# A change to a kernel

A Trainium2 kernel in Tile. Each change is traced through the code before it is run; then its result is given, and at the end why.

## The inputs

From the reference program:

~~~python
D_MODEL = 1024
BATCH = 1
SEQ = 256
DEPTH = 2
CTX_LEN = 256
GRID_W = 64
EPS = 1e-6
A_WIDTH = D_MODEL // 4
A_HEADS = 4
A_HEAD_DIM = A_WIDTH // A_HEADS
CHUNK = 128
B_WIDTH = D_MODEL // 2
B_HEADS = 4
B_V_DIM = B_WIDTH // B_HEADS
B_QK_DIM = B_V_DIM // 2
ROPE_AXIS_DIM = B_QK_DIM // 2
ROPE_THETA = 10000.0
Q_BLOCK = 128
C_WIDTH = D_MODEL // 4
C_CONV = 31
MIX_WIDTH = A_WIDTH + B_WIDTH + C_WIDTH
QK_COLS = B_HEADS * 2 * B_QK_DIM
COL_A = 0
COL_Q = COL_A + 2 * A_WIDTH
COL_K = COL_Q + QK_COLS
COL_V = COL_K + QK_COLS
COL_C = COL_V + B_WIDTH
IN_COLS = COL_C + 2 * C_WIDTH
D_FF = ((8 * D_MODEL // 3 + 127) // 128) * 128
FFN_CONV = 3
F32 = jnp.float32
CHUNK_2 = 64
HEAD_DIM = 64
ROT_DIM = HEAD_DIM // 4
ROPE_THETA_2 = 500000.0
N_HEADS_A = 6
N_HEADS_B = 5
N_HEADS_C = 5
WIDTH_A = N_HEADS_A * HEAD_DIM
WIDTH_B = N_HEADS_B * HEAD_DIM
WIDTH_C = N_HEADS_C * HEAD_DIM
MIX_WIDTH_2 = WIDTH_A + WIDTH_B + WIDTH_C
IDX_HEADS = 8
IDX_DIM = 64
TOPK_MAX = 256
def setup_inputs(seed=0):
    out = dict(first_inputs(seed))
    for name, value in second_inputs(seed + 1).items():
        if name != "x":
            out[name + "_2"] = value
    return out
def setup_inputs(seed=0):
    import zlib
    import numpy as np
    out = dict(_drawn_inputs(seed))
    spreads = {}
    factors = {'ln_v_g': 3.315,
     'ln_v_b': 7.24,
     'b_s': 7.297,
     'q_norm_g': 5.54,
     'k_norm_g': 5.204,
     'conv_b': 8.0,
     'ln_c_g': 4.159,
     'ln_c_b': 8.0,
     'ffn_conv_b': 4.86,
     'ada_b_2': 5.612,
     'norm1_g_2': 5.146,
     'rel_bias_2': 4.992,
     'norm2_g_2': 3.903}
    for name, (base, spread) in spreads.items():
        noise = np.random.default_rng([zlib.crc32(name.encode()), seed]).standard_normal(out[name].shape)
        drawn = base * np.exp(spread * noise) if base else spread * noise
        out[name] = __import__('jax').numpy.asarray(drawn.astype(out[name].dtype))
    for name, factor in factors.items():
        out[name] = (out[name] * factor).astype(out[name].dtype)
    return out
~~~

## The kernel

This version passes the check below. Parts that the changes do not touch are left out, as marked.

~~~python
import math
from contextlib import ExitStack, contextmanager
import numpy as np
import concourse.bass as bass
import concourse.tile as tile
from concourse import mybir
F32 = mybir.dt.float32
F32R = mybir.dt.float32r
I32 = mybir.dt.int32
AF = mybir.ActivationFunctionType
ALU = mybir.AluOpType
AX = mybir.AxisListType
PSUM = bass.MemoryType.PSUM
D = 1024
NC = 8
DFF = 2816
EPS = 1e-6
NEG = -1e30
GELU_C = math.sqrt(2.0 / math.pi)
GROUPS = ((0, 8), (8, 8), (16, 6))
TMQ_W = (256, 256, 80, 256, 256, 256)
TMV_W = (256, 256, 256, 256)
# ... lines 23 to 35 left out
CM1_N = _o
CP2 = {}
_o = 0
for _n, _w in (("b_mod", 48), ("n1", 8), ("n2", 8), ("bfm", 34)):
    CP2[_n] = (_o, _o + _w)
    _o += _w
CP2_N = _o
C0_N = 128 + 128 + 128 + 8
C1_N = 512 + 384
INV1 = np.asarray([1065353216, 1058010522, 1050798235, 1043732615, 1036831949, 1030116803, 1023510242, 1016180025,
                   1008981770, 1001931932, 995049015, 988353832, 981668463, 974350870, 967166815, 960132947],
                  np.uint32).view(np.float32)
INV2 = np.asarray([0x3F800000, 0x3E4693AF, 0x3D1A08C8, 0x3BEEF74E, 0x3AB95D22, 0x398FC8F8, 0x385F10C4, 0x372D07A7],
                  np.uint32).view(np.float32)
LATE_CONV = 600
ORDER = {0: "q0 k0 v0 q1 s k1 s v1 s c0 s c1 t s a0 s a1 f s g f f f s f f n f f f f".split(),
         1: "q0 k0 v0 q1 s k1 s v1 c0 s c1 t a0 a1 s g n".split()}
FILL_MIX, FILL_OUT, FILL_DOWN = 0, {("a", 0): 2, ("a", 1): 2, ("b", 0): 2, ("b", 1): 2}, 2
FILL_PAIR0 = (0, 1, 1, 1, 1, 0, 0, 0, 0, 0, 0)
DOTS = {("a", 0): [(("a", 1), f) for f in range(48)],
        ("a", 1): [(("b", 0), f) for f in range(12, 44)],
        ("b", 0): [(("b", 1), f) for f in range(4, 44)]}
WI = "q0 k0 v0 q1 k1 v1 c0 c1 a0 a1".split()
DOT_PAIR = {("a", 0): 5, ("a", 1): 4, ("b", 0): 4}
class Kern:
    def __init__(self, nc, tc, A, out, dbg=None):
        self.nc, self.tc, self.A, self.out = nc, tc, A, out
        self.dbg = dbg or {}
        self.uid = 0
    def nm(self, s):
        self.uid += 1
        return f"{s}_{self.uid}"
    def T(self, pool, shape, tag, dt=F32, bufs=None):
        kw = {} if bufs is None else {"bufs": bufs}
        return pool.tile(shape, dt, tag=tag, name=self.nm(tag), **kw)
    def P(self, tag):
        return self.ps[tag].tile([128, 512], F32, tag=tag, name=self.nm("ps" + tag))
    def probe(self, name, ap):
        if name in self.dbg:
            self.nc.sync.dma_start(self.dbg[name], ap)
    def act(self, out, in_, func, **kw):
        self.nc.scalar.activation(out, in_, func, **kw)
    def ts(self, out, in0, s1, s2=None, op0=ALU.mult, op1=None):
        if s2 is None:
            self.nc.vector.tensor_scalar(out, in0, s1, None, op0=op0)
        else:
            self.nc.vector.tensor_scalar(out, in0, s1, s2, op0=op0, op1=op1)
    def tt(self, out, a, b, op):
        self.nc.vector.tensor_tensor(out, a, b, op=op)
    def stt(self, out, in0, s, in1, op0, op1):
        self.nc.vector.scalar_tensor_tensor(out, in0, s, in1, op0=op0, op1=op1)
    def mm(self, out, lhsT, rhs, start, stop):
        self.nc.tensor.matmul(out, lhsT, rhs, start=start, stop=stop)
    def tr(self, out, in_):
        self.nc.tensor.transpose(out, in_, self.ident[:])
    @contextmanager
    def late(self, by):
        p = self.tc.cur_priority
        self.tc.cur_priority = p + by
        yield
        self.tc.cur_priority = p + (self.tc.cur_priority - p - by)
    def rsqrt(self, x, n, pool=False):
        y = self.T(self.small, [128, n], f"rs_y{n}")
        a = self.T(self.small, [128, n], f"rs_a{n}")
        t = self.T(self.small, [128, n], f"rs_t{n}")
        self.ts(y[:].bitcast(I32), x.bitcast(I32), -0.5, float(0x5F3759DF), ALU.mult, ALU.add)
        if pool:
            g = self.nc.gpsimd
            g.tensor_scalar(t[:], x, -0.5, None, op0=ALU.mult)
            for _ in range(3):
                g.tensor_tensor(a[:], y[:], y[:], op=ALU.mult)
                g.tensor_tensor(a[:], a[:], t[:], op=ALU.mult)
                g.tensor_scalar(a[:], a[:], 1.5, None, op0=ALU.add)
                g.tensor_tensor(y[:], y[:], a[:], op=ALU.mult)
            return y
        self.ts(t[:], x, -0.5)
        for _ in range(3):
            self.tt(a[:], y[:], y[:], ALU.mult)
            self.tt(a[:], a[:], t[:], ALU.mult)
            self.stt(y[:], a[:], 1.5, y[:], ALU.add, ALU.mult)
        return y
    def load_units(self, n):
        while self.loaded < min(n, self.wend):
            src, kc, w, kind = self.wlist[self.loaded]
            pieces, o = [], 0
            shapes = [(kc, 128)] * (w // 128) if kind == "c" else [(4, w)] * (kc // 4)
            for nk, nw in shapes:
                raw = self.T(self.rawp, [128, nk, nw], "raw")
# ... lines 124 to 126 left out
                if kind not in ("c", "k"):
                    pieces.append(raw)
                    continue
                hi = self.T(self.hlp, [128, nk, nw], "whi", F32R)
                lo = self.T(self.hlp, [128, nk, nw], "wlo", F32R)
                hv, lv = hi[:].rearrange("p k w -> p (k w)"), lo[:].rearrange("p k w -> p (k w)")
                self.act(hv, rv, AF.Copy)
                self.tt(lv, rv, hv.bitcast(F32), ALU.subtract)
                pieces.append((hi, lo))
            self.units.append((pieces, kc))
            self.loaded += 1
    def unit(self, mod=False):
        i = self.used
        assert (self.wlist[i][3] not in ("c", "k")) == mod, (i, self.wlist[i][3])
        self.load_units(i + 1 + self.ahead)
        self.used += 1
        u = self.units[i]
        self.units[i] = None
        return u
    def mm_fm(self, ps, unit, c0, rhs, kcs=None, parts=None, order=None, first=True, last=True):
        pieces, kc = unit
        hi, lo = pieces[c0 // 128]
        lst = []
        for k in range(kc):
            if kcs is not None and k not in kcs:
                continue
            rows = slice(0, 128) if parts is None or k not in parts else parts[k]
            lst.append((hi[rows, k, :], lo[rows, k, :], *rhs(k, rows)))
        if order is not None:
            lst = [lst[i] for i in order]
        n = len(lst)
        for i, (wh, wl, rh, rl) in enumerate(lst):
            self.mm(ps, wh, rh, first and i == 0, False)
            self.mm(ps, wh, rl, False, False)
            self.mm(ps, wl, rh, False, last and i == n - 1)
    def mm_tm(self, ps, unit, lhs):
        pieces, kc = unit
        for k in range(kc):
            hi, lo = pieces[k // 4]
            hh, hl = lhs(k)
            self.mm(ps, hh, hi[:, k % 4, :], k == 0, False)
            self.mm(ps, hl, hi[:, k % 4, :], False, False)
            self.mm(ps, hh, lo[:, k % 4, :], False, k == kc - 1)
    def mod_calc(self, key, u, halves, tag="md"):
        _, stat, modT, cp = self.mods[key]
        ps = self.P(tag)
# ... lines 173 to 183 left out
        self.tt(m, m, cp[0][:, b0:b0 + 2].unsqueeze(2).to_broadcast([128, 2, 2]), ALU.add)
    def dots(self, n):
        dotq, cond, pool = self.dot_of
        for _ in range(min(n, len(dotq))):
            key, f = dotq.pop(0)
            _, _, modT, cp = self.mods[key]
            w = self.T(pool, [128, D], "dw", bufs=2)
            self.nc.sync.dma_start(w[:], self.A["wmt"][2 * (key[0] == "b") + key[1] - 1, f])
            ss = (0, 1) if key[0] == "a" and f < 16 else (0,)
            for s in ss:
                j = w if s == ss[-1] else self.T(pool, [128, D], "dw", bufs=2)
                self.nc.vector.tensor_tensor_reduce(j[:], w[:], cond[2 if key[0] == "b" else s][:], 1.0, 0.0, ALU.mult,
                                                    ALU.add, accum_out=modT[:, f, s:s + 1])
            b = cp[0][:, cp[1] + f:cp[1] + f + 1]
            self.ts(modT[:, f, 0:len(ss)], modT[:, f, 0:len(ss)], b, op0=ALU.add)
    def fill(self, n):
        for _ in range(n):
            if self.used < len(self.wlist) and self.wlist[self.used][3] not in ("c", "k"):
                key, u = self.wlist[self.used][3]
                self.mod_calc(key, u, self.unit(mod=True)[0])
    def sq_add(self, s, c):
        x = self.x[s][:, c, :]
        if c == 0:
            self.acc[s] = self.T(self.tmp, [128, 256], "acc", bufs=2)
            self.act(self.acc[s][:], x, AF.Square)
        else:
            sq = self.T(self.tmp, [128, 256], "t1")
            self.act(sq[:], x, AF.Square)
            self.tt(self.acc[s][:], self.acc[s][:], sq[:], ALU.add)
    def norm_rb(self, s):
        acc = self.acc[s]
        ps = self.P("tp")
        for b in range(2):
            self.mm(ps[:, b:b + 1], acc[:, 128 * b:128 * b + 128], self.ones[:, 0:1], True, True)
        t = self.T(self.small, [128, 2], "nst")
        self.ts(t[:], ps[:, 0:2], 1.0 / D, EPS, ALU.mult, ALU.add)
        r = self.rsqrt(t[:], 2)
        dg = self.T(self.tmp, [128, 2, 128], "t1")
        for b in range(2):
            self.ts(dg[:, b, :], self.ident[:], r[:, b:b + 1])
        pb = self.P("tp")
        self.mm(pb[:, 0:256], self.ones[:], dg[:].rearrange("p b t -> p (b t)"), True, True)
        return pb
    def norm(self, streams, key, gcol, sh, sc, h, step=8):
        modT = self.mods[key][2]
        cp = self.mods[key][3][0]
        pbs = [self.rb.pop(s, None) or self.norm_rb(s) for s in streams]
        a = {s: self.T(self.small, [128, 8], "nA") for s in streams}
        for c in range(NC):
            for i, s in enumerate(streams):
                if c % step == 0:
                    self.stt(a[s][:, c:c + step], modT[:, 8 * sc + c:8 * sc + c + step, s], 1.0,
                             cp[:, gcol + c:gcol + c + step], ALU.add, ALU.mult)
                u = self.T(self.tmp, [128, 256], "t1")
                hi = h[:, c, 0, 256 * i:256 * i + 256]
                lo = h[:, c, 1, 256 * i:256 * i + 256]
                shc = modT[:, 8 * sh + c, s:s + 1]
                self.stt(u[:], self.x[s][:, c, :], a[s][:, c:c + 1], pbs[i][:, 0:256], ALU.mult, ALU.mult)
                self.act(hi, u[:], AF.Identity, bias=shc)
                self.stt(lo, u[:], shc, hi.bitcast(F32), ALU.add, ALU.subtract)
    def resid(self, ps, streams, key, g, m):
        modT = self.mods[key][2]
        for i, s in enumerate(streams):
            x = self.x[s][:, m, :]
            self.stt(x, ps[:, 256 * i:256 * i + 256], modT[:, 8 * g + m, s:s + 1], x, ALU.mult, ALU.add)
    def split(self, hi, lo, src, scale):
        self.act(hi, src, AF.Copy, scale=scale)
        self.stt(lo, src, scale, hi.bitcast(F32), ALU.mult, ALU.subtract)
    def layer1(self, l):
        nc, tc = self.nc, self.tc
        key = ("a", l)
        last = l == 1
        streams = (0,) if last else (0, 1)
        T = 256 * len(streams)
        lam_init = 0.8 - 0.6 * math.exp(-0.3 * l)
        cp = self.cp[key]
        W = lambda n: slice(*CP1[n])
        M = lambda n: slice(*CM1[n])
        h = self.T(self.hp, [128, 8, 2, 512], "h", F32R)
        self.norm((0, 1), key, CP1["n1"][0], 0, 1, h, step=2 if l == 0 else 8)
        if l == 0:
            self.probe("h0", h[:].bitcast(F32))
        with ExitStack() as es:
            mp = es.enter_context(tc.tile_pool(name=f"mix{l}", bufs=1))
            t2 = es.enter_context(tc.tile_pool(name=f"mixt{l}", bufs=1))
            w2 = lambda n=512: self.T(t2, [128, n], "w2", bufs=self.nw2)
            wE = lambda: self.T(t2, [128, 512], "wE", bufs=self.nwE)
            mixA = self.T(mp, [128, 2, 2, T], "mixA", F32R)
            mixB, mixC = {}, []
            cm = self.T(mp, [128, 256], "cm")
            nc.scalar.dma_start(cm[:], self.A["cm1"][l, :, 0:256])
            cma = self.T(mp, [128, CM1_N - 512], "cma")
            nc.scalar.dma_start(cma[:], self.A["cm1"][l, :, 512:CM1_N])
            MA = lambda n: slice(CM1[n][0] - 512, CM1[n][1] - 512)
            lam = self.T(self.small, [128, 4], "lam")
            lt = w2()
# ... lines 280 to 283 left out
            self.act(lam[:, 2:4], lam[:, 0:2], AF.Exp)
            self.tt(lam[:, 0:1], lam[:, 2:3], lam[:, 3:4], ALU.subtract)
            self.ts(lam[:, 1:2], lam[:, 0:1], lam_init, -1.0, ALU.add, ALU.mult)
            gl = self.T(self.small, [128, 1], "gl")
# ... lines 288 to 308 left out
            def conv_in(c):
                u = self.unit()
                pa, pg = self.P("mm"), self.P("mm")
                self.mm_fm(pa[:, 0:T], u, 0, fm)
                self.mm_fm(pg[:, 0:T], u, 128, fm)
                th = w2()
                self.act(th[:, 0:T], pg[:, 0:T], AF.Tanh, scale=0.5)
                self.stt(cbuf[:, c, :, 15:271], th[:, 0:T].rearrange("p (s t) -> p s t", s=nS), 1.0,
                         pa[:, 0:T].rearrange("p (s t) -> p s t", s=nS), ALU.add, ALU.mult)
# ... lines 318 to 320 left out
            def qk(w, u0, npair, dst):
                u = self.unit()
                for pr in range(npair):
# ... lines 324 to 335 left out
                    self.tt(qn[:].rearrange("p (g d) -> p g d", d=64), qs[:].rearrange("p (g d) -> p g d", d=64),
                            r[:].unsqueeze(2).to_broadcast([128, 8, 64]), ALU.mult)
                    qr, sc = qn, qkg[:, 0:1] if w == "q" else qkg[:, 1:2]
                    if pr == 0:
                        qr, sc = w2(), -0.125 if w == "q" else 1.0
                        q4 = qn[:].rearrange("p (b g d) -> p b g d", b=2, d=64)
                        m2 = sq
# ... lines 343 to 358 left out
            def vproj(u0):
                if not Vt:
                    Vt.append(self.T(mp, [128, 4, 512], "V"))
                V = Vt[0]
                u = self.unit()
                for pr in range(2):
                    ps = self.P("mm")
                    for b in range(2):
                        self.mm_tm(ps[:, 256 * b:256 * b + 256], u, tmb(2 * pr + b))
                    self.act(V[:, 2 * pr:2 * pr + 2, 256 * u0:256 * u0 + 256],
                             ps[:].rearrange("p (b d) -> p b d", b=2), AF.Copy)
            def attn(u0, qb):
# ... lines 371 to 375 left out
                V = Vt[0]
                for i in range(2):
                    hd = 2 * u0 + i
                    E = []
# ... lines 380 to 420 left out
            def gelu2(dst, ps):
                t = w2()
                th = w2()
                n = dst.shape[-1]
                self.act(t[:, 0:n], ps, AF.Square, scale=math.sqrt(0.044715))
                self.stt(t[:, 0:n], t[:, 0:n], 1.0, ps, ALU.add, ALU.mult)
                self.act(th[:, 0:n], t[:, 0:n], AF.Tanh, scale=GELU_C)
                self.stt(dst, th[:, 0:n], 1.0, ps, ALU.add, ALU.mult)
# ... lines 429 to 449 left out
            def gm_u():
                u2 = gm["u"] = self.T(mp, [128, 2, T], "u2")
                u = self.unit()
                for c in range(2):
                    ps = self.P("mm")
                    self.mm_fm(ps[:, 0:T], u, 128 * c, fm)
                    gelu2(u2[:, c, :], ps[:, 0:T])
            wsv = cma[:, MA("ws")].rearrange("p (h t) -> p h t", h=4)
            bsv = cma[:, MA("bs")].rearrange("p (c t) -> p c t", c=2)
            def gate():
# ... lines 460 to 467 left out
                for c in range(2):
# ... lines 469 to 478 left out
                    self.stt(gb[:, 0:T], gb[:, 0:T], 0.5, u2[:, c, :], ALU.mult, ALU.mult)
                    self.split(mixA[:, c, 0, :], mixA[:, c, 1, :], gb[:, 0:T], 1.0)
            cyb = []
            def conv_taps():
                cy = self.T(mp, [128, 2, T], "cy")
                cyb.append(cy)
                for k in range(31):
                    for c in range(2):
                        yv = cy[:, c, :].rearrange("p (s t) -> p s t", s=nS)
                        iv = cbuf[:, c, :, k:k + 256]
                        if k == 0:
                            bias = cp[:, CP1["cb"][0] + c:CP1["cb"][0] + c + 1]
                            self.ts(yv, iv, cw[:, c, 0:1], bias, ALU.mult, ALU.add)
                        else:
                            self.stt(yv, iv, cw[:, c, k:k + 1], yv, ALU.mult, ALU.add)
            def conv_norm():
# ... lines 495 to 497 left out
                for pr in range(nS):
# ... lines 499 to 511 left out
                    for b in range(2):
                        self.ts(cn[:, 2 * pr + b, :], ps[:, 256 * b:256 * b + 256], mv[:, b, 0:1], r[:, b:b + 1],
                                ALU.subtract, ALU.mult)
                for c in range(2):
                    ps = self.P("tp")
# ... lines 517 to 522 left out
                    self.stt(z[:, 0:T], th[:, 0:T], 1.0, z[:, 0:T], ALU.add, ALU.mult)
                    self.split(mixC[0][:, c, 0, :], mixC[0][:, c, 1, :], z[:, 0:T], 0.5)
            todo = [(u0, qb) for u0 in range(2) for qb in range(2 * nS)]
            before = []
            def step():
                cur = attn(*todo.pop(0))
                if before:
                    attn_fin(*before.pop())
                before.append(cur)
            for w in ORDER[l]:
                if w[0] in "qk":
                    qk(w[0], int(w[1]), nS if w[0] == "q" else 2, qT if w[0] == "q" else kT)
                elif w[0] == "v":
                    vproj(int(w[1]))
                elif w[0] == "c":
                    conv_in(int(w[1]))
                elif w == "t":
                    with self.late(LATE_CONV):
                        conv_taps()
                elif w == "f":
                    self.fill(1)
                else:
                    {"s": step, "a0": gm_v, "a1": gm_u, "g": gate, "n": conv_norm}[w]()
            attn_fin(*before.pop())
            assert not todo
            if l == 0:
                self.probe("qT", qT[:])
                self.probe("kT", kT[:])
                self.probe("V", Vt[0][:])
            mk = {0: (mixA, 0), 1: (mixA, 1), 2: (mixB[0], 0), 3: (mixB[0], 1), 4: (mixB[1], 0), 5: (mixB[1], 1),
                  6: (mixC[0], 0), 7: (mixC[0], 1)}
            mx = lambda k, rows: tuple(mk[k][0][rows, mk[k][1], j, :] for j in range(2))
            for q in range(4):
                u = self.unit()
                for i in range(2):
                    m = 2 * q + i
                    ps = self.P("mm")
                    self.mm_fm(ps[:, 0:T], u, 128 * i, mx, order=(0, 1, 6, 7, 2, 3, 4, 5))
                    self.resid(ps, streams, key, 2, m)
                    for s in streams:
                        self.sq_add(s, m)
        self.fill(FILL_OUT[key])
        if l == 0:
            self.probe("xmid", self.x[0][:])
            self.probe("xcmid", self.x[1][:])
        self.ffn(key, streams, CP1["n2"][0], conv=True)
    def ffn(self, key, streams, gcol, conv):
        nc, tc = self.nc, self.tc
        nS = len(streams)
        T = 256 * nS
        cp = self.cp[key]
        h = self.T(self.hp, [128, 8, 2, T], "h", F32R)
        self.norm(streams, key, gcol, 3, 4, h)
        fm = lambda k, rows: (h[rows, k, 0, :], h[rows, k, 1, :])
        with ExitStack() as es:
            fp = es.enter_context(tc.tile_pool(name=self.nm("ffn"), bufs=1))
            w2 = lambda: self.T(fp, [128, T], "w2", bufs=self.nf2)
            hids = {}
            dotq = list(DOTS.get(key, ()))
            cond = {}
            self.dot_of = (dotq, cond, fp)
            def dot_prep():
                for i in sorted({2 if k[0] == "b" else i for k, _ in dotq for i in range(2)}):
                    cr = self.T(fp, [128, D], "dw", bufs=2)
                    ct = cond[i] = self.T(fp, [128, D], f"ct{i}")
                    nc.scalar.dma_start(cr[:], self.A["crep"][:, i, :])
                    self.act(ct[:], cr[:], AF.Tanh, scale=0.5)
                    self.stt(ct[:], ct[:], 1.0, cr[:], ALU.add, ALU.mult)
                    self.act(ct[:], ct[:], AF.Copy, scale=0.5)
            def pairs(g):
                c0, n = GROUPS[g]
                if nS == 2:
                    hid, p0 = self.T(fp, [128, n, 2, T], "hid", F32R, bufs=2), 0
                else:
                    hid, p0 = hids[0] if hids else self.T(fp, [128, 22, 2, T], "hid", F32R), c0
                hids[g] = hid
                for p in range(n // 2):
                    ug = self.unit()
                    pg = []
                    for i in range(2):
                        ps = self.P("mm")
                        self.mm_fm(ps[:, 0:T], ug, 128 * i, fm)
                        c = c0 + 2 * p + i
                        y, th = w2(), w2()
                        if conv:
                            o, b = CP1["fw"][0] + 3 * c, CP1["fb"][0] + c
                            self.act(y[:], ps[:, 0:T], AF.Identity, scale=cp[:, o + 1:o + 2], bias=cp[:, b:b + 1])
                            yv = y[:].rearrange("p (s t) -> p s t", s=nS)
                            pv = ps[:, 0:T].rearrange("p (s t) -> p s t", s=nS)
                            self.stt(yv[:, :, 1:256], pv[:, :, 0:255], cp[:, o:o + 1], yv[:, :, 1:256], ALU.mult, ALU.add)
                            self.stt(yv[:, :, 0:255], pv[:, :, 1:256], cp[:, o + 2:o + 3], yv[:, :, 0:255], ALU.mult, ALU.add)
                            self.act(th[:], y[:], AF.Tanh, scale=0.5)
                            self.stt(y[:], th[:], 1.0, y[:], ALU.add, ALU.mult)
                        else:
                            self.act(th[:], ps[:, 0:T], AF.Tanh, scale=0.5)
                            self.stt(y[:], th[:], 1.0, ps[:, 0:T], ALU.add, ALU.mult)
                        pg.append(y)
                    uv = self.unit()
                    for i in range(2):
                        ps = self.P("sc")
                        self.mm_fm(ps[:, 0:T], uv, 128 * i, fm)
                        y = pg[i]
                        self.tt(y[:], y[:], ps[:, 0:T], ALU.mult)
                        self.split(hid[:, p0 + 2 * p + i, 0, :], hid[:, p0 + 2 * p + i, 1, :], y[:], 0.5)
                    if key == ("a", 0):
                        self.fill(FILL_PAIR0[c0 // 2 + p])
                    if c0 // 2 + p == 0:
                        dot_prep()
                    else:
                        self.dots(DOT_PAIR.get(key, 0))
            def down(g):
                hid = hids[g]
                hd = lambda k, rows: (hid[rows, k, 0, :], hid[rows, k, 1, :])
                for q in range(4):
                    u = self.unit()
                    for i in range(2):
                        ps = self.P("mm")
                        self.mm_fm(ps[:, 0:T], u, 128 * i, hd)
                        self.resid(ps, streams, key, 5, 2 * q + i)
                        if g == 2:
                            for s in streams:
                                self.sq_add(s, 2 * q + i)
            def down_all():
                hid = hids[0]
                for q in range(4):
                    us = [self.unit() for _ in range(3)]
                    for i in range(2):
                        ps = self.P("mm")
                        for g in range(3):
                            c0 = GROUPS[g][0]
                            hd = lambda k, rows: (hid[rows, c0 + k, 0, :], hid[rows, c0 + k, 1, :])
                            self.mm_fm(ps[:, 0:T], us[g], 128 * i, hd, first=g == 0, last=g == 2)
                        self.resid(ps, streams, key, 5, 2 * q + i)
                        self.sq_add(0, 2 * q + i)
            if nS == 2:
                pairs(0)
                pairs(1)
                down(0)
                pairs(2)
                down(1)
                down(2)
            else:
                pairs(0)
                pairs(1)
                pairs(2)
                down_all()
            self.fill(FILL_DOWN)
            assert not dotq
    def layer2(self, l):
        nc, tc = self.nc, self.tc
        key = ("b", l)
        cp = self.cp[key]
        h = self.T(self.hp, [128, 8, 2, 256], "h", F32R)
        self.norm((0,), key, CP2["n1"][0], 0, 1, h)
        fm = lambda k, rows: (h[rows, k, 0, :], h[rows, k, 1, :])
        tmb = lambda b: (lambda k: (h[:, k, 0, 128 * b:128 * b + 128], h[:, k, 1, 128 * b:128 * b + 128]))
        with ExitStack() as es:
            mp = es.enter_context(tc.tile_pool(name=f"bm{l}", bufs=1))
            w2 = lambda: self.T(mp, [128, 512], "w2", bufs=self.nb2)
            tmq = self.T(mp, [128, 2, 1360], "tmq")
            tmv = self.T(mp, [128, 2, 1024], "tmv")
            bfm = self.T(mp, [128, 34], "bfm")
            self.ts(bfm[:, 0:5], cp[:, CP2["bfm"][0]:CP2["bfm"][0] + 5], 0.125)
            self.ts(bfm[:, 5:10], cp[:, CP2["bfm"][0] + 5:CP2["bfm"][0] + 10], 1.0)
            self.ts(bfm[:, 10:34], cp[:, CP2["bfm"][0] + 10:CP2["bfm"][0] + 34], 0.5)
            def tproj(dst, off, w, boff):
                br = self.T(mp, [128, 256], "br", bufs=2)
                nc.scalar.dma_start(br[:, 0:w], self.A["brow"][l, :, boff:boff + w])
                u = self.unit()
                ps = self.P("mm")
                for b in range(2):
                    self.mm_tm(ps[:, 256 * b:256 * b + w], u, tmb(b))
                self.tt(dst[:, :, off:off + w], ps[:].rearrange("p (b w) -> p b w", b=2)[:, :, 0:w],
                        br[:, 0:w].unsqueeze(1).to_broadcast([128, 2, w]), ALU.add)
# ... lines 697 to 700 left out
            def rope(v, H):
                cs = self.rope2[:, 0, :, :].unsqueeze(2).to_broadcast([128, 2, H, 8])
                sn = self.rope2[:, 1, :, :].unsqueeze(2).to_broadcast([128, 2, H, 8])
                x1, x2 = v[:, :, :, 0:8], v[:, :, :, 8:16]
                t = [w2()[:, 0:16 * H].rearrange("p (b h d) -> p b h d", b=2, d=8) for _ in range(4)]
                self.tt(t[0], x1, cs, ALU.mult)
                self.tt(t[1], x2, sn, ALU.mult)
                self.tt(t[2], x2, cs, ALU.mult)
                self.tt(t[3], x1, sn, ALU.mult)
                self.tt(x1, t[0], t[1], ALU.subtract)
                self.tt(x2, t[2], t[3], ALU.add)
            rope(tmq[:, :, 0:512].rearrange("p b (h d) -> p b h d", d=64), 8)
# ... lines 713 to 725 left out
            self.act(kiT, pt[:, 0:256], AF.Copy)
            def transp(dst, c0, n, src0, scale):
                pt = self.P("tp")
                for c in range(n):
                    for b in range(2):
                        self.tr(pt[:, 256 * c + 128 * b:256 * c + 128 * b + 128],
                                tmq[:, b, src0 + 128 * (c0 + c):src0 + 128 * (c0 + c) + 128])
                self.act(dst[:, c0:c0 + n, :], pt[:, 0:256 * n].rearrange("p (c t) -> p c t", c=n), AF.Copy, scale=scale)
            transp(qiT, 0, 2, 0, 1.0)
            transp(qiT, 2, 2, 0, 1.0)
# ... lines 736 to 743 left out
            for t in range(2):
# ... lines 745 to 748 left out
                for rnd in range(4 // per):
# ... lines 750 to 755 left out
                    for p in range(2):
                        rel = w2()
                        self.act(rel[:], pss[p][:], AF.Relu)
                        for i in range(per):
                            hd = 2 * (rnd * per + i) + p
                            rv = rel[:, nk * i:nk * i + nk]
                            if done == 0:
                                self.ts(av, rv, wi[:, t, hd:hd + 1], 0.0, ALU.mult, ALU.add)
                            else:
                                self.stt(av, rv, wi[:, t, hd:hd + 1], av, ALU.mult, ALU.add)
                            done += 1
# ... lines 767 to 796 left out
            U = self.c1[:, 0:512].rearrange("p (b t) -> p b t", b=2)
# ... lines 798 to 821 left out
            def pair(slot, heads):
# ... lines 823 to 829 left out
                for p in range(2):
# ... lines 831 to 849 left out
                    self.act(e[:, 0:384], pt[:, 0:384], AF.Copy)
                    v0 = tmv[:, 0, voff:voff + 64]
                    v1 = tmv[:, 1, voff:voff + 64]
                    pr = po[64 * p:64 * p + 64, :]
                    self.mm(pr[:, 0:128], v0, e[:, 0:128], True, True)
                    self.mm(pr[:, 128:256], v0, e[:, 128:256], True, False)
                    self.mm(pr[:, 128:256], v1, e[:, 256:384], False, True)
                self.act(ot[:, slot, 0, :], po[:, 0:256], AF.Copy)
                self.tt(ot[:, slot, 1, :], po[:, 0:256], ot[:, slot, 0, :].bitcast(F32), ALU.subtract)
            for c in range(3):
                pair(c, [(qaT[:, c, :], kaT[:, c, :], 64 * (2 * c + p), msk) for p in range(2)])
# ... lines 861 to 866 left out
            def dmask(hd):
                bl = w2()
                for b in range(2):
                    self.ts(bl[:, 128 * b:128 * b + 128], self.ones[:], nlf[:, b, hd:hd + 1])
                pF = self.P("tp")
                self.mm(pF[:, 0:256], bl[:, 0:128], U[:, 0, :], True, False)
                self.mm(pF[:, 0:256], bl[:, 128:256], U[:, 1, :], False, True)
                dm = self.T(mp, [128, 384], "dm", bufs=2)
                for t in range(2):
                    sl = slice(128 * t, 128 * t + 128 * (t + 1))
                    self.stt(dm[:, sl], pF[:, 0:128 * (t + 1)], Fq[:, t, hd:hd + 1], cmask[:, sl], ALU.add, ALU.add)
                return dm
            for c in range(2):
                pair(5 + c, [(qkT[:, 2 + c, :], qkT[:, 7 + c, :], 704 + 64 * (2 * c + p), dmask(2 * c + p)) for p in range(2)])
# ... lines 881 to 884 left out
            for q in range(12):
# ... lines 886 to 889 left out
                for i in range(2):
                    c = 2 * q + i
                    self.act(gt[:, c, :], ps[:, 256 * i:256 * i + 256], AF.Tanh, scale=0.5, bias=bfm[:, 10 + c:11 + c])
            self.fill(FILL_MIX)
            yt = self.T(self.hp, [128, 8, 2, 256], "h", F32R)
            of = lambda k, rows: (ot[rows, k, 0, :], ot[rows, k, 1, :])
            lo_, hi_ = {7: slice(0, 64)}, {7: slice(64, 128)}
            for q in range(4):
                u = self.unit()
                for i in range(2):
# ... lines 900 to 907 left out
                    self.stt(tb[:], gt[:, 8 + m, :], 1.0, pB[:, 0:256], ALU.add, ALU.mult)
                    self.tt(ta[:], ta[:], tb[:], ALU.add)
                    tb = self.T(self.tmp, [128, 256], "t1")
                    self.stt(tb[:], gt[:, 16 + m, :], 1.0, pC[:, 0:256], ALU.add, ALU.mult)
                    self.tt(ta[:], ta[:], tb[:], ALU.add)
                    self.split(yt[:, m, 0, :], yt[:, m, 1, :], ta[:], 0.5)
            yf = lambda k, rows: (yt[rows, k, 0, :], yt[rows, k, 1, :])
            for q in range(4):
                u = self.unit()
                for i in range(2):
                    m = 2 * q + i
                    ps = self.P("mm")
                    self.mm_fm(ps[:, 0:256], u, 128 * i, yf)
                    self.resid(ps, (0,), key, 2, m)
                    self.sq_add(0, m)
        self.fill(FILL_OUT[key])
        if l == 0:
            self.probe("x2mid", self.x[0][:])
        self.ffn(key, (0,), CP2["n2"][0], conv=False)
    def rope_tables(self):
        nc = self.nc
        pos = self.T(self.cst, [128, 2], "pos", I32)
        nc.scalar.dma_start(pos[:], self.A["pos"])
        pf = self.T(self.cst, [128, 2], "posf")
        nc.vector.tensor_copy(pf[:], pos[:])
        ang = self.T(self.cst, [128, 2, 8], "ang")
        self.rope2 = self.T(self.cst, [128, 2, 2, 8], "rope2")
        for b in range(2):
            self.ts(ang[:, b, :], self.inv2, pf[:, b:b + 1])
        n = self.T(self.cst, [128, 2, 8], "rn")
        r = self.T(self.cst, [128, 2, 2, 8], "rr")
        MAGIC = 12582912.0
        self.ts(n[:], ang[:], 1.0 / (2 * math.pi))
        self.ts(n[:], n[:], MAGIC, op0=ALU.add)
        self.ts(n[:], n[:], -MAGIC, op0=ALU.add)
        c1 = 6.28125
        rem = 2 * math.pi - c1
        c2 = math.floor(rem * 2 ** 19) / 2 ** 19
        c3 = math.floor((rem - c2) * 2 ** 30) / 2 ** 30
        c4 = rem - c2 - c3
        rs = r[:, 1, :, :]
        self.stt(rs, n[:], -c1, ang[:], ALU.mult, ALU.add)
        for c in (c2, c3, c4):
            self.stt(rs, n[:], -c, rs, ALU.mult, ALU.add)
# ... lines 952 to 955 left out
        PI = 3.1415925
# ... lines 957 to 959 left out
    def run(self, upto=None):
        nc, tc, A = self.nc, self.tc, self.A
        with ExitStack() as es:
            pool = lambda n, **k: es.enter_context(tc.tile_pool(name=n, **k))
# ... lines 964 to 968 left out
            self.ps = {"mm": pool("psmm", bufs=2, space=PSUM), "sc": pool("pssc", bufs=2, space=PSUM),
                       "at": pool("psat", bufs=1, space=PSUM),
                       "tp": pool("pstp", bufs=2, space=PSUM), "md": pool("psmd", bufs=1, space=PSUM)}
            cst = self.cst
            c3 = self.T(cst, [128, 3, 8], "c3")
            nc.scalar.dma_start(c3[:], A["c3"])
            c0 = self.T(cst, [128, C0_N], "c0")
            nc.scalar.dma_start(c0[:], A["c0"])
            b1 = es.enter_context(ExitStack())
            xcp = b1.enter_context(tc.tile_pool(name="xcp", bufs=1))
            self.x = [self.T(p, [128, 8, 256], "x") for p in (self.xp, xcp)]
            for s in range(2):
                nc.scalar.dma_start(self.x[s][:], A["xs"][s])
            self.ident = c0[:, 0:128]
            self.rope1 = c0[:, 128:384]
            self.inv2 = c0[:, 384:392]
            self.ones = self.T(cst, [128, 128], "ones")
            nc.vector.memset(self.ones[:], 1.0)
# ... lines 987 to 1002 left out
            modq = [((b, l), u) for b in "ab" for l in range(2) for u in range(24) if ((b, l), 2 * u) not in dotted][8:]
            def md(n):
                for _ in range(min(n, len(modq))):
                    (b, l), u = modq.pop(0)
                    self.wlist.append((A["wm1" if b == "a" else "wm2"][l, u], 8, 256, ((b, l), u)))
            def wt(src, kind="c", kc=8, w=256):
                self.wlist.append((src, kc, w, kind))
            self.wlist, self.units, self.loaded, self.used = [], [], 0, 0
            def ffn_units(b, l):
                g, v, d0, d1 = A[f"fg{b}"][l], A[f"fv{b}"][l], A[f"fd{b}"][l], A[f"fe{b}"][l]
                def prs(gi):
                    for p in range(GROUPS[gi][0] // 2, (GROUPS[gi][0] + GROUPS[gi][1]) // 2):
                        wt(g[p])
                        wt(v[p])
                        if (b, l) == ("a", 0):
                            md(FILL_PAIR0[p])
                def dn(gi):
                    for q in range(4):
                        wt(d0[gi, q]) if gi < 2 else wt(d1[q], kc=6)
                if (b, l) == ("a", 0):
                    prs(0), prs(1), dn(0), prs(2), dn(1), dn(2)
                else:
                    prs(0), prs(1), prs(2)
                    for q in range(4):
                        wt(d0[0, q]), wt(d0[1, q]), wt(d1[q], kc=6)
                md(FILL_DOWN)
            marks = []
            for l in range(2):
                for w in ORDER[l]:
                    if w in WI:
                        wt(A["wi1"][l, WI.index(w)], "c" if w in ("c0", "c1", "a1") else "k")
                    elif w == "f":
                        md(1)
                for q in range(4):
                    wt(A["wo1"][l, q])
                md(FILL_OUT[("a", l)])
                ffn_units("a", l)
                marks.append(len(self.wlist))
            for l in range(2):
                o = 0
                for w in TMQ_W + TMV_W:
                    wt(A["wt2"][l, :, 8 * o:8 * (o + w)], "k", 8, w)
                    o += w
                for q in range(17):
                    wt(A["wf2"][l, q])
                md(FILL_MIX)
                for q in range(4):
                    wt(A["wb2"][l, q])
                for q in range(4):
                    wt(A["wo2"][l, q])
                md(FILL_OUT[("b", l)])
                ffn_units("b", l)
                marks.append(len(self.wlist))
            assert not modq
            nc.scalar.dma_start(self.cp[("a", 1)][:], A["cp1"][1])
            self.acc, self.rb = [None, None], {}
            with tc.tile_pool(name="start", bufs=8) as sp:
                order = (0, 4, 1, 5, 2, 6, 3, 7)
                for i, u in enumerate(order):
                    raw = self.T(sp, [128, 8, 256], "sraw")
                    nc.sync.dma_start(raw[:].rearrange("p k w -> p (k w)"), A["wm1"][0, u])
                    self.mod_calc(("a", 0), u, (raw[:, 0:4, :], raw[:, 4:8, :]), ("md", "mm", "sc")[i % 3])
                for s in range(2):
                    for c in range(NC):
# ... lines 1067 to 1069 left out
            ring = lambda n, b: tc.tile_pool(name=n, bufs=b, side="right")
            self.hp = b1.enter_context(tc.tile_pool(name="hp1", bufs=1))
# ... lines 1072 to 1074 left out
            for l in range(2):
# ... lines 1076 to 1078 left out
                self.mods[("b", l)] = (A["wm2"][l], st2, mt, (cp, 0))
            with ring("raw0", 3) as self.rawp, ring("hl0", 4) as self.hlp:
                self.ahead, self.wend = 1, marks[0]
                self.layer1(0)
            self.probe("x0", self.x[0][:])
            self.probe("xc0", self.x[1][:])
            if upto == "L0":
                return
            cst = self.cst = pool("cst2", bufs=1, side="right")
            self.c1 = self.T(cst, [128, C1_N], "c1")
            nc.scalar.dma_start(self.c1[:], A["c1"])
            fg = self.T(cst, [128, 8], "fg")
            nc.scalar.dma_start(fg[:], A["fg"])
# ... lines 1092 to 1097 left out
            if upto == "L1":
                return
            b1.close()
            self.hp = pool("hp2", bufs=1)
            for l in range(2):
                self.layer2(l)
                self.probe(f"x{2 + l}", self.x[0][:])
                if upto == f"B{l}":
                    return
            pb = self.norm_rb(0)
            for c in range(NC):
# ... lines 1109 to 1111 left out
def _fm(v):
    v = np.asarray(v)
    return np.ascontiguousarray(np.moveaxis(v.reshape(v.shape[:-1] + (-1, 128)), -1, 0))
def _units(w, kind="c"):
    K, N = w.shape
    if kind == "k":
        u = w.reshape(K // 128, 128, N // 256, 256).transpose(2, 1, 0, 3)
    else:
        u = w.reshape(K // 128, 128, N // 256, 2, 128).transpose(2, 1, 3, 0, 4)
    return np.ascontiguousarray(u.reshape(N // 256, 128, (K // 128) * 256))
def _rep(v):
    v = np.asarray(v).reshape(-1)
    return np.broadcast_to(v, (128, v.size))
def layout(I):
    f32 = np.float32
    A = {}
    perm = np.arange(64).reshape(2, 2, 16).transpose(1, 0, 2).reshape(-1)
    swap = np.concatenate([perm[32:], perm[:32]])
    ident = np.eye(128, dtype=f32)
    inv = INV1
    t = np.arange(256)
    ang = np.stack([(t // 64).astype(f32)[:, None] * inv, (t % 64).astype(f32)[:, None] * inv], 1).astype(f32)
    cos, sin = np.cos(ang).astype(f32).reshape(256, 32), np.sin(ang).astype(f32).reshape(256, 32)
    cosf = np.concatenate([cos, cos], 1).reshape(2, 128, 64).transpose(1, 0, 2).reshape(128, 128)
    sinf = np.concatenate([-sin, sin], 1).reshape(2, 128, 64).transpose(1, 0, 2).reshape(128, 128)
    A["c0"] = np.concatenate([ident, cosf, sinf, np.broadcast_to(INV2, (128, 8))], 1)
    U = (t[:, None] <= t[None, :]).astype(f32).reshape(2, 128, 256).transpose(1, 0, 2).reshape(128, 512)
# ... lines 1139 to 1150 left out
    for l in range(2):
# ... lines 1152 to 1154 left out
        cp.append(np.concatenate([_fm(I["b_mod"][l]), _fm(I["norm1_g"][l]), _fm(I["norm2_g"][l]), cw, _fm(I["conv_b"][l]),
                                  _fm(I["ln_c_g"][l]), _fm(I["ln_c_b"][l]), _fm(I["subln_g"][l]), _fm(I["ln_v_g"][l]),
                                  _fm(I["ln_v_b"][l]), np.tile(qg[perm], 2)[:, None], np.tile(kg[perm], 2)[:, None], fw,
# ... lines 1158 to 1168 left out
    Q, K, V = 512 + qk, 1024 + qk, seg(1536, 512)
# ... lines 1170 to 1176 left out
    def ffn(b, wg, wv, wd):
        A["fg" + b] = np.stack([_units(wg[l]) for l in range(2)])
        A["fv" + b] = np.stack([_units(wv[l]) for l in range(2)])
        A["fd" + b] = np.stack([np.stack([_units(wd[l][1024 * g:1024 * g + 1024]) for g in range(2)]) for l in range(2)])
        A["fe" + b] = np.stack([_units(wd[l][2048:]) for l in range(2)])
# ... lines 1182 to 1214 left out
def kernel(**inputs):
# ... lines 1216 to 1221 left out
    A = {n: nc.dram_tensor(f"in_{n}", a.shape, _mybir.dt.from_np(a.dtype), kind="ExternalInput").ap()
         for n, a in arrays.items()}
    out = nc.dram_tensor("out", (8, 128, 256), F32, kind="ExternalOutput").ap()
# ... lines 1225 to 1230 left out
~~~

## The check

Each version is built for the chip and then run in the instruction-level simulator with its race detector on. The run must end, and the outputs must be finite and agree with the reference within bounds. A version can fail by a data race, a semaphore race, a deadlock, NaN or inf, wrong values, a read of memory that it has not written, or a refusal by the build. The simulator fills memory that was never written with NaN and refuses most reads of bytes that still belong to an earlier tile. Tile gives a tile its slot at its first write; tiles of one tag take their slots in the order in which the code first writes them, while other ready work may be reordered; a deadlock over slots is found when the kernel is built.

## Change 1, to the kernel above

~~~diff
--- before.py
+++ after.py
@@ -48,10 +48,10 @@
 INV2 = np.asarray([0x3F800000, 0x3E4693AF, 0x3D1A08C8, 0x3BEEF74E, 0x3AB95D22, 0x398FC8F8, 0x385F10C4, 0x372D07A7],
                   np.uint32).view(np.float32)
 LATE_CONV = 600
-ORDER = {0: "q0 k0 v0 q1 s k1 s v1 s c0 s c1 t s a0 s a1 f s g f f f s f f n f f f f".split(),
+ORDER = {0: "q0 k0 v0 q1 s k1 s v1 s c0 s c1 t s a0 s a1 f s g f f f s f f n f f f f f f".split(),
          1: "q0 k0 v0 q1 s k1 s v1 c0 s c1 t a0 a1 s g n".split()}
 FILL_MIX, FILL_OUT, FILL_DOWN = 0, {("a", 0): 2, ("a", 1): 2, ("b", 0): 2, ("b", 1): 2}, 2
-FILL_PAIR0 = (0, 1, 1, 1, 1, 0, 0, 0, 0, 0, 0)
+FILL_PAIR0 = (0, 1, 1, 0, 0, 0, 0, 0, 0, 0, 0)
 DOTS = {("a", 0): [(("a", 1), f) for f in range(48)],
         ("a", 1): [(("b", 0), f) for f in range(12, 44)],
         ("b", 0): [(("b", 1), f) for f in range(4, 44)]}
@@ -77,13 +77,12 @@
         self.nc.scalar.activation(out, in_, func, **kw)
     def ts(self, out, in0, s1, s2=None, op0=ALU.mult, op1=None):
         if s2 is None:
-            self.nc.vector.tensor_scalar(out, in0, s1, None, op0=op0)
-        else:
-            self.nc.vector.tensor_scalar(out, in0, s1, s2, op0=op0, op1=op1)
+            return self.nc.vector.tensor_scalar(out, in0, s1, None, op0=op0)
+        return self.nc.vector.tensor_scalar(out, in0, s1, s2, op0=op0, op1=op1)
     def tt(self, out, a, b, op):
-        self.nc.vector.tensor_tensor(out, a, b, op=op)
+        return self.nc.vector.tensor_tensor(out, a, b, op=op)
     def stt(self, out, in0, s, in1, op0, op1):
-        self.nc.vector.scalar_tensor_tensor(out, in0, s, in1, op0=op0, op1=op1)
+        return self.nc.vector.scalar_tensor_tensor(out, in0, s, in1, op0=op0, op1=op1)
     def mm(self, out, lhsT, rhs, start, stop):
         self.nc.tensor.matmul(out, lhsT, rhs, start=start, stop=stop)
     def tr(self, out, in_):
@@ -220,7 +219,7 @@
         r = self.rsqrt(t[:], 2)
         dg = self.T(self.tmp, [128, 2, 128], "t1")
         for b in range(2):
-            self.ts(dg[:, b, :], self.ident[:], r[:, b:b + 1])
+            self.chain = self.ts(dg[:, b, :], self.ident[:], r[:, b:b + 1])
         pb = self.P("tp")
         self.mm(pb[:, 0:256], self.ones[:], dg[:].rearrange("p b t -> p (b t)"), True, True)
         return pb
@@ -240,7 +239,7 @@
                 shc = modT[:, 8 * sh + c, s:s + 1]
                 self.stt(u[:], self.x[s][:, c, :], a[s][:, c:c + 1], pbs[i][:, 0:256], ALU.mult, ALU.mult)
                 self.act(hi, u[:], AF.Identity, bias=shc)
-                self.stt(lo, u[:], shc, hi.bitcast(F32), ALU.add, ALU.subtract)
+                self.normed = self.stt(lo, u[:], shc, hi.bitcast(F32), ALU.add, ALU.subtract)
     def resid(self, ps, streams, key, g, m):
         modT = self.mods[key][2]
         for i, s in enumerate(streams):
@@ -261,6 +260,9 @@
         M = lambda n: slice(*CM1[n])
         h = self.T(self.hp, [128, 8, 2, 512], "h", F32R)
         self.norm((0, 1), key, CP1["n1"][0], 0, 1, h, step=2 if l == 0 else 8)
+        if l:
+            with tc.issue_after(self.chain.ins):
+                self.fill(FILL_DOWN)
         if l == 0:
             self.probe("h0", h[:].bitcast(F32))
         with ExitStack() as es:
@@ -561,7 +563,6 @@
                     self.resid(ps, streams, key, 2, m)
                     for s in streams:
                         self.sq_add(s, m)
-        self.fill(FILL_OUT[key])
         if l == 0:
             self.probe("xmid", self.x[0][:])
             self.probe("xcmid", self.x[1][:])
@@ -573,6 +574,8 @@
         cp = self.cp[key]
         h = self.T(self.hp, [128, 8, 2, T], "h", F32R)
         self.norm(streams, key, gcol, 3, 4, h)
+        with self.tc.issue_after(self.chain.ins):
+            self.fill(FILL_OUT[key])
         fm = lambda k, rows: (h[rows, k, 0, :], h[rows, k, 1, :])
         with ExitStack() as es:
             fp = es.enter_context(tc.tile_pool(name=self.nm("ffn"), bufs=1))
@@ -626,10 +629,11 @@
                         self.split(hid[:, p0 + 2 * p + i, 0, :], hid[:, p0 + 2 * p + i, 1, :], y[:], 0.5)
                     if key == ("a", 0):
                         self.fill(FILL_PAIR0[c0 // 2 + p])
-                    if c0 // 2 + p == 0:
-                        dot_prep()
-                    else:
-                        self.dots(DOT_PAIR.get(key, 0))
+                    with tc.issue_after(self.normed.ins):
+                        if c0 // 2 + p == 0:
+                            dot_prep()
+                        else:
+                            self.dots(DOT_PAIR.get(key, 0))
             def down(g):
                 hid = hids[g]
                 hd = lambda k, rows: (hid[rows, k, 0, :], hid[rows, k, 1, :])
@@ -666,7 +670,6 @@
                 pairs(1)
                 pairs(2)
                 down_all()
-            self.fill(FILL_DOWN)
             assert not dotq
     def layer2(self, l):
         nc, tc = self.nc, self.tc
@@ -674,6 +677,8 @@
         cp = self.cp[key]
         h = self.T(self.hp, [128, 8, 2, 256], "h", F32R)
         self.norm((0,), key, CP2["n1"][0], 0, 1, h)
+        with tc.issue_after(self.chain.ins):
+            self.fill(FILL_DOWN)
         fm = lambda k, rows: (h[rows, k, 0, :], h[rows, k, 1, :])
         tmb = lambda b: (lambda k: (h[:, k, 0, 128 * b:128 * b + 128], h[:, k, 1, 128 * b:128 * b + 128]))
         with ExitStack() as es:
@@ -920,7 +925,6 @@
                     self.mm_fm(ps[:, 0:256], u, 128 * i, yf)
                     self.resid(ps, (0,), key, 2, m)
                     self.sq_add(0, m)
-        self.fill(FILL_OUT[key])
         if l == 0:
             self.probe("x2mid", self.x[0][:])
         self.ffn(key, (0,), CP2["n2"][0], conv=False)
@@ -1025,7 +1029,8 @@
                     prs(0), prs(1), prs(2)
                     for q in range(4):
                         wt(d0[0, q]), wt(d0[1, q]), wt(d1[q], kc=6)
-                md(FILL_DOWN)
+                if (b, l) != ("b", 1):
+                    md(FILL_DOWN)
             marks = []
             for l in range(2):
                 for w in ORDER[l]:
~~~

### Trace

1. The diff in order.
   - `ORDER[0]` gains two `f` at its end. `FILL_PAIR0` loses two ones.
   - `ts`, `tt`, `stt` return the Vector instruction.
   - `self.chain` is set on the last `dg` write in `norm_rb`, and `self.normed` on the last `lo` write in `norm`.
   - `layer1`: for l = 1, `fill(FILL_DOWN)` comes after `norm`. `fill(FILL_OUT[key])` before `ffn` goes.
   - `ffn`: `fill(FILL_OUT[key])` now follows its `norm`. `dot_prep`/`dots` run under `issue_after(self.normed.ins)`. The closing `fill(FILL_DOWN)` goes.
   - `layer2`: `fill(FILL_DOWN)` now follows `norm`, and the `FILL_OUT` fill moves into `ffn`.
   - Work list: `md(FILL_DOWN)` is skipped for ("b", 1).
   - Touched: `modT` columns, tags `raw` and `md`, the indices `used` and `loaded`.

2. New names. `self.chain` is set by the first `norm_rb`. The `rb` dictionary starts empty, so any entry popped later must come from an earlier call. `self.normed` is set by `norm` before the pairs of the same `ffn`. `ffn` defines `tc` in `nc, tc = self.nc, self.tc`. The helper adds an edge only to instructions on the engine of the given instruction, here Vector, and both anchors are traced earlier. No backward edge comes from these names.

3. Number of modulation units. `dotted` is built in left-out lines; the matching printed lists are `DOTS`. With them, ("a",0) has 24 units, ("a",1) has none, ("b",0) drops f 12..43 and keeps u 0..5, 22, 23, and ("b",1) drops f 4..43 and keeps u 0, 1, 22, 23. The sum is 36, and `[8:]` leaves 28. The old list took 10+2+4+2 = 18, then 2+2, 2+2 and 2, which is 28. The new list takes 12+2+2+2 = 18, then 2+2, 2+2, 2, again 28. `assert not modq` holds.

4. Is ("a",0) served in time? The twelve `f` take u 8..19, that is f 16..39. The mixer residual reads gate f 16..23, and the `ffn` norm reads f 24..39. Both are traced earlier. After that norm, `FILL_OUT` takes u 20, 21. Pairs 1 and 2 take u 22, 23. `down(0)` reads f 40..47 after `pairs(0)` and `pairs(1)`. This layer closes: `FILL_PAIR0 = (0, 1, 1, 0, ...)` delivers the last two before `down(0)`.

5. Is ("a",1) served? All 48 of its f come from `dots`, 5 per pair over pairs 1..10, so 50 slots for 48 entries. `assert not dotq` holds and the norm of `layer1(1)` reads them afterwards.

6. Where do the two `FILL_DOWN` units of ("a",0) load? `ffn_units` appends them before `marks.append(len(self.wlist))`. Let M = marks[0]; they are M-2 and M-1. The last unit used in `layer1(0)` is `down(2)`, q = 3, at index M-3. It calls `self.load_units(i + 1 + self.ahead)` with `ahead` = 1, giving min(M-1, M) = M-1. So unit M-2 is loaded there, from `self.rawp` of `ring("raw0", 3)`, as two raw pieces kept in `self.units`.
   The `with ring("raw0", 3)` block then ends. Before the change the closing fill used both units inside it. Now unit M-2 is read by `mod_calc` in `layer1(1)`, after the pool has closed and after `cst2`, on the same right side, has been opened and `c1` written. `self.c1` is 896 × 4 = 3584 bytes per partition; each raw piece is 4 × 256 × 4 = 4096 bytes. The later read names a tile of a closed pool. How the builder treats such an access is not shown and the Trainium skill does not say; the finding stands as a use outside the pool's life, possible rather than certain in its effect.

7. Which units arrive when for ("b",0)? After the 16 units of ("a",0), the list gives ("b",0) u 0, 1 (f 0..3) to the `FILL_DOWN` in `layer1(1)`. Next u 2, 3 (f 4..7) go to `FILL_OUT` in the `ffn` of ("a",1). Then u 4, 5 (f 8..11) belong to the next `FILL_DOWN`, formerly at the end of that `ffn`. Now it stands in `layer2(0)` after
   `self.norm((0,), key, CP2["n1"][0], 0, 1, h)`.

8. What does that norm read? With sc = 1 and the default step 8, at c = 0 it executes `self.stt(a[s][:, c:c + step], modT[:, 8 * sc + c:8 * sc + c + step, s], 1.0, ...)`, which is `modT[:, 8:16, 0]`. Who writes f 8..11 earlier? `DOTS[("a", 1)]` starts at f 12 for ("b",0), so not `dots`. The start loop writes only key ("a",0). The units traced so far reach f 7. Columns 8..11 have no earlier printed writer; columns 12..15 do.
   Could an omitted line fill `mt`? Its allocation is partly left out; a constant fill would give wrong scales, and nothing printed supplies the true values there.

9. Could the scheduler move the fill ahead of the norm? The norm is traced first, so the later writes of f 8..11 by `mod_calc` are writes after a read of the same columns and are ordered behind it. The added `issue_after(self.chain.ins)` affects only Vector work and brings no value forward. So the read sees memory without data on every schedule.
   The NaN-filled columns would give `a[s]` entries 0..3 NaN, and `u` for channel blocks 0..3 NaN.

10. Same question for ("b",1). `FILL_OUT` in the `ffn` of ("b",0) takes ("b",0) u 22, 23, in time for its down residuals f 40..47. `FILL_DOWN` in `layer2(1)` takes ("b",1) u 0, 1 (f 0..3) after its norm, while that norm reads shifts `modT[:, 0..7]`. `DOTS[("b", 0)]` starts at f 4. The same fault occurs again. The last two, u 22, 23, come in the `ffn` before `down_all`, in time.

11. Unit order against the list: the fill at the top of `layer1(1)` and of `layer2` meets the md entries before the first `unit()`, and `FILL_OUT` after the `ffn` norm meets its entries before `fg`. The extra `f` sit before `wo1`. No index assertion in `unit` fires. For ("b",0) the `FILL_DOWN` entries are consumed at the top of `layer2(1)`. Space changes nowhere.

12. Weighing. Two faults agree in kind: a modulation weight tile of `raw0` read after its pool closed, and, certain in the printed order, `modT[:, 8:12, 0]` read by the first norm of `layer2` before any write. The forecast is a failure by a read of memory without its own data. NaN spreading is the nearest alternative name for the second fault, and a build refusal or slot deadlock for the first.

Verdict before the run: it reads memory that it has not written, or goes out of bounds (chance of passing: 3 in 100).

### Result

The version read memory that it had not written, or went out of bounds.

~~~text
RuntimeError: Attempt to read data for sbuf tensor modb0_68_353 (id: 61) accessed memory that's partially uninitialized
~~~

## Trying a fix

Steps 7 and 8 found it: `modb0_68_353` is likely `modT` of ("b",0), whose columns 8..11 lack a writer before the first norm of `layer2`. Step 10 has the same slip for ("b",1), columns 0..3. Units must arrive earlier; step 6's closed-pool read is also mended.

~~~diff
--- before.py
+++ after.py
@@ -51,5 +51,5 @@
 ORDER = {0: "q0 k0 v0 q1 s k1 s v1 s c0 s c1 t s a0 s a1 f s g f f f s f f n f f f f f f".split(),
          1: "q0 k0 v0 q1 s k1 s v1 c0 s c1 t a0 a1 s g n".split()}
-FILL_MIX, FILL_OUT, FILL_DOWN = 0, {("a", 0): 2, ("a", 1): 2, ("b", 0): 2, ("b", 1): 2}, 2
+FILL_MIX, FILL_OUT, FILL_DOWN = 0, {("a", 0): 2, ("a", 1): 4, ("b", 0): 2, ("b", 1): 0}, 2
 FILL_PAIR0 = (0, 1, 1, 0, 0, 0, 0, 0, 0, 0, 0)
 DOTS = {("a", 0): [(("a", 1), f) for f in range(48)],
@@ -1084,5 +1084,5 @@
                 self.mods[("b", l)] = (A["wm2"][l], st2, mt, (cp, 0))
             with ring("raw0", 3) as self.rawp, ring("hl0", 4) as self.hlp:
-                self.ahead, self.wend = 1, marks[0]
+                self.ahead, self.wend = 1, marks[0] - FILL_DOWN
                 self.layer1(0)
             self.probe("x0", self.x[0][:])
~~~

Four units after the second norm of ("a",1) write f 4..11 of ("b",0). Later fills shift by two units: ("b",1) f 0..3 land in the `ffn` of ("b",0), before their norm. The count stays 18+4+2+2+2 = 28. Ending the first ring at `marks[0] - FILL_DOWN` leaves those two units to the next ring, likely opened in left-out lines before `layer1(1)`. The remaining risk is that ring's limits or a slot deadlock; passing is likely. Chance of passing: 85 in 100.

The patched version passed the check.

The run confirms the patch as a whole (it was not run on a chip). It cures the fault: f 8..11 of ("b",0) and f 0..3 of ("b",1) get real values before their norms. It gives up the ("b",1) `FILL_OUT` fill. By the printed lists, putting `layer2`'s fill before its norm would also serve, at the cost of that move; this was not run. The `marks[0] - FILL_DOWN` hunk, untested alone, guesses at left-out ring lines.

## Why change 1 failed

The deciding rule is the check's: a read needs bytes that were written. Order after a read cannot supply them, so the fill placed behind the norm comes too late on every schedule. In the kernel before the change, the `self.fill(FILL_DOWN)` that closed the `ffn` of ("a", 1) wrote these columns first.

A chip would be harmed (not run): the code places the read before the write, so stale SBUF bytes would enter the scales.

The trace in hindsight. The forecast of the trace was right, and steps 7 to 9 decided it. The 28-unit count, 50 slots for 48 entries, and 4096-byte pieces recount correctly.

Step 12 goes too far in "Two faults agree in kind": one fault is shown. The build accepted the `raw0` tile of unit M-2, loaded early and used in `layer1(1)`, and no run named it. Step 6's order, `c1` written before that late read, is program order only: where `c1` falls on the tile's bytes, Tile holds the first write of `c1` until the last use of the tile written there earlier. The patched version no longer loads that unit in the first ring.

The repeat in step 10, f 0..3 of ("b", 1), follows from the printed lists, though the failing run stopped before it; it is absent from the patched version. Step 8 rested partly on the left-out allocation, which the message settles as not filled. Step 9's NaN did not get to spread, because the simulator refused the read itself.

To carry over. When fills that supply table columns move past a reader such as a norm, list which columns each fill and each `dots` range delivers before that reader and compare them with all the columns that it reads, for every layer.
